# A change to a kernel

A Trainium2 kernel in raw Bass. Each change is traced through the code before it is run; then its result is given, and at the end why.

## The inputs

From the reference program:

~~~python
D_MODEL = 1024
BATCH = 1
SEQ = 1024
DEPTH = 1
DEC_BATCH = 1
DEC_SEQ = 32
PAST_LEN = 1024
CHUNK = 64
D_MIX = D_MODEL
D_RET = D_MIX // 2
H_RET = 4
DK_RET = D_RET // H_RET
DV_RET = DK_RET
D_CONV = D_MIX - D_RET
CONV_W = 3
D_IN = 4 * D_RET + 3 * D_CONV
ROPE_THETA = 10000.0
RMS_EPS = 1e-6
PEER_HEADS = 8
N_KEYS = 128
N_EXPERTS = N_KEYS * N_KEYS
PEER_TOPK = 16
D_KEY = 256
D_KEY_HALF = D_KEY // 2
PEER_BLOCK = 256
kernel_name = "hybrid_retention_shortconv_peer_stream_step"
_drawn_inputs = setup_inputs
def setup_inputs(seed: int = 0) -> dict:
    key = jax.random.key(seed)
    ks = jax.random.split(key, 16)
    nrm = jax.random.normal
    f32 = jnp.float32
    return {
        "x_prompt": nrm(ks[0], (BATCH, SEQ, D_MODEL), f32),
        "x_sample": nrm(ks[1], (DEC_BATCH, DEC_SEQ, D_MODEL), f32),
        "state_ret": nrm(ks[2], (DEPTH, DEC_BATCH, H_RET, DK_RET, DV_RET), f32),
        "state_conv": nrm(ks[3], (DEPTH, DEC_BATCH, CONV_W - 1, D_CONV), f32),
        "norm_mix_g": 1.0 + 0.02 * nrm(ks[4], (DEPTH, D_MODEL), f32),
        "w_in": nrm(ks[5], (DEPTH, D_MODEL, D_IN), f32) * D_MODEL ** -0.5,
        "conv_w": nrm(ks[6], (DEPTH, CONV_W, D_CONV), f32) * CONV_W ** -0.5,
        "w_out": nrm(ks[7], (DEPTH, D_MIX, D_MODEL), f32) * D_MIX ** -0.5,
        "norm_ffn_g": 1.0 + 0.02 * nrm(ks[8], (DEPTH, D_MODEL), f32),
        "peer_wq": nrm(ks[9], (DEPTH, D_MODEL, PEER_HEADS * D_KEY), f32) * D_MODEL ** -0.5,
        "peer_keys1": nrm(ks[10], (DEPTH, PEER_HEADS, N_KEYS, D_KEY_HALF), f32) * D_KEY_HALF ** -0.5,
        "peer_keys2": nrm(ks[11], (DEPTH, PEER_HEADS, N_KEYS, D_KEY_HALF), f32) * D_KEY_HALF ** -0.5,
        "peer_u": nrm(ks[12], (DEPTH, N_EXPERTS, D_MODEL), f32) * D_MODEL ** -0.5,
        "peer_v": nrm(ks[13], (DEPTH, N_EXPERTS, D_MODEL), f32) * PEER_HEADS ** -0.5,
        "norm_final_g": 1.0 + 0.02 * nrm(ks[14], (D_MODEL,), f32),
    }
def setup_inputs(seed=0):
    import zlib
    import numpy as np
    out = dict(_drawn_inputs(seed))
    spreads = {}
    factors = {'norm_ffn_g': 2.89, 'norm_final_g': 2.874}
    for name, (base, spread) in spreads.items():
        noise = np.random.default_rng([zlib.crc32(name.encode()), seed]).standard_normal(out[name].shape)
        drawn = base * np.exp(spread * noise) if base else spread * noise
        out[name] = __import__('jax').numpy.asarray(drawn.astype(out[name].dtype))
    for name, factor in factors.items():
        out[name] = (out[name] * factor).astype(out[name].dtype)
    return out
~~~

## The kernel

This version passes the check below. Parts that the changes do not touch are left out, as marked.

~~~python
from contextlib import ExitStack
import concourse.bass as bass
from concourse import mybir
F32 = mybir.dt.float32
I32 = mybir.dt.int32
U32 = mybir.dt.uint32
ALU = mybir.AluOpType
ACT = mybir.ActivationFunctionType
AX_X = mybir.AxisListType.X
P = 128
D = 1024
KC = D // P
SEQ = 1024
DEC = 32
TOK = SEQ + DEC
TILES = SEQ // P
SAMPLE = TILES
H = 4
RET = H * P
CH = (D - RET) // P
PH = 8
BLK = 2 * PH
NK = 128
TOPK = 16
STEPS = PH * TOPK
QUADS = P // DEC
TOTAL = TILES * STEPS + STEPS // QUADS
RING = 7
BUFFERS = 3
UNIT = 256
RET_UNITS = 4 * RET // UNIT
CONV_UNITS = 3 * CH
EPS = 1e-6
LOWEST = -3.0e38
GROUPS = [(0, 1), (2, 3, 4), (5, 6, 7, SAMPLE)]
# ... lines 36 to 38 left out
RET_EVERY = [4, 3, 3]
# ... lines 40 to 47 left out
LATER_AT = {4: (369, 11), 6: (654, 16), 7: (775, 10), SAMPLE: (856, 9)}
# ... lines 49 to 52 left out
QUADS_IN = 0
def rows_of(t):
    return P if t < SAMPLE else DEC
def group_of(t):
    return [j for j, tiles in enumerate(GROUPS) if t in tiles][0]
def width(j):
    return sum(rows_of(t) for t in GROUPS[j])
def column(t):
    return P * (t - GROUPS[group_of(t)][0])
def place(t):
    return GROUPS[group_of(t)].index(t)
def first_use_at(j):
    return FIRST_USE[j]
# ... lines 66 to 69 left out
def out_at(t):
    j = group_of(t)
    after = mix_at(SAMPLE) + 22 + 10 * place(t) if j == 2 else mix_at(t) + 22
    return max(after, conv_at(j) + CONV_EVERY[j] * CONV_UNITS + 2 + 10 * place(t))
# ... lines 74 to 89 left out
def outs_before_back(t):
    return sum(out_at(u) <= end_of(t) for u in range(TILES + 1))
# ... lines 92 to 98 stand in the diff
def x_turn(t):
    return [x[1:] for x in TURNS].index((t, "x"))
# ... lines 101 to 127 left out
        first, every = LATER_AT[t]
# ... lines 129 to 140 left out
def copied(n):
    return copies_before(PASSES[n][3] + 1)
def scores_before(slot):
    return sum(keys_at(h, t) < slot for h, t in SCORES)
def turns_before(slot):
    return sum(x[0] < slot for x in TURNS)
# ... lines 147 to 166 left out
def use_at(j, kind, unit, t=None):
    return [x[:3] for x in USES[j]].index((kind, unit, t))
# ... lines 169 to 172 left out
def taken_after(j, q):
    kind, _, t, slot = USES[j][q]
    if j == 0 and t == 1:
# ... lines 176 to 182 stand in the diff
def taken(j, q):
    flat = [x[0] for u in USES[:j] for x in u] + [x[0] for x in USES[j][:q + 1]]
    by_act = flat[-1] in ("ret", "C")
    return "act" if by_act else "dve", sum((k in ("ret", "C")) == by_act for k in flat)
# ... lines 187 to 214 left out
def layer_kernel(nc, xT, x, w_ret, w_conv, w_out, wq, keysT, uv, g_mix, g_ffn, g_fin, conv_par,
                 ret_state, cos_sin, decay_p, decay_s, edge_p, edge_s, block_decay, ident, sel, iota,
                 y, out_ret_p, out_ret_s, out_conv_p, out_conv_s):
    with ExitStack() as ctx:
        def sb(name, shape, dt=F32):
            return ctx.enter_context(nc.sbuf_tensor(name, shape, dt))
        def sem(name):
            return ctx.enter_context(nc.semaphore(name))
        wide = max(width(j) for j in range(len(GROUPS)))
        ring = sb("ring", [P, RING, 2 * D])
# ... lines 225 to 229 left out
        conv_out = sb("conv_out", [P, CH, wide])
        conv_tmp = sb("conv_tmp", [P, 2, wide + 4])
        turn = sb("turn", [P, 2 * D])
# ... lines 233 to 235 left out
        pairs_left = sb("pairs_left", [P, 2, 2 * NK])
        top_v = sb("top_v", [P, 2, TOPK])
        top_i = sb("top_i", [P, 2, TOPK], U32)
# ... lines 239 to 243 left out
        pick_f = sb("pick_f", [P, TOPK])
        idx = sb("idx", [P, 5, STEPS], I32)
# ... lines 246 to 248 left out
        xn = sb("xn", [P, 2, D])
# ... lines 250 to 253 left out
        ident_sb = sb("ident_sb", [P, P])
# ... lines 255 to 262 left out
        eps_sb = sb("eps_sb", [P, 1])
# ... lines 264 to 270 stand in the diff
        ret_o = rot[:, 0:H, :]
# ... lines 272 to 274 left out
        pairs = pairs_left[:, 0, :].rearrange("p (i j) -> p i j", i=TOPK)
# ... lines 276 to 281 stand in the diff
        def xnT_of_group(j):
            at = xn_in if j else turn
            return at[:, 0:KC * width(j)].rearrange("p (k c) -> p k c", k=KC)
        def qk_of(t):
            return qkvg[:, t % 3, 0:2 * RET] if t < SAMPLE else x1[:, 2, :]
# ... lines 287 to 294 left out
        def gatedT_of(t):
            return vg_of(t)[:, RET:].rearrange("p (h c) -> p h c", h=H) if t < SAMPLE else gatedT_s[:, :, :]
        def x1_of(t):
            return x1[:, t % 3, :] if t < SAMPLE else vg_of(5)
        def turned_of(t):
            return xn[:, t, :] if t < 2 else qk_of(t) if t < SAMPLE else vg_of(6)
        def scores_of(t, h):
            if t not in LATER:
                return scores[:, :, :]
            if t == 6:
                return qk_of(5 + h // 4)[:, h % 4 * 2 * NK:(h % 4 + 1) * 2 * NK].rearrange("p (s k) -> p s k", s=2)
            at = qkvg[:, 1, :] if t == SAMPLE else turn
# ... lines 307 to 312 stand in the diff
            return qk_of(t)
        def x_of(t):
            return x1_of(t) if residual_stays(t) else qk_of(t)
        def residual_in(eng, t):
            eng.wait_ge(x_in[t], 16)
# ... lines 318 to 320 left out
        x1_ps = ctx.enter_context(nc.psum_tensor("x1_ps", [P, D], F32))
        tp = ctx.enter_context(nc.psum_tensor("tp", [P, 2, 512], F32))
        mm = ctx.enter_context(nc.psum_tensor("mm", [P, 2, 512], F32))
# ... lines 324 to 330 left out
        def query_bank(n, s):
            w = pass_width(n)
# ... lines 333 to 338 stand in the diff
                return qT[:, s * 2 * P:s * 2 * P + w]
            return conv_tmp[:, 0, 0:w] if s else qT[:, 0:w]
        def xnT_of_first():
            return qk_of(0).rearrange("p (k c) -> p k c", k=KC)
        def xnT_of_pass(n):
            j, h, tiles = PASSES[n][:3]
            if tiles == (0,):
                return xnT_of_first()
            at = column(tiles[0])
            return xnT_of_group(j)[:, :, at:at + pass_width(n)]
        consts_in, w_out_in, keys_in, par_in, g_mix_in = (sem("consts_in"), sem("w_out_in"), sem("keys_in"),
                                                          sem("par_in"), sem("g_mix_in"))
# ... lines 351 to 357 stand in the diff
        x_ahead_in = {t: sem(f"x_ahead_in{t}") for t in range(4, TILES + 1)}
        last_ret_in, early_in = sem("last_ret_in"), sem("early_in")
        ret_in = [sem(f"ret_in{u}") for u in range(RING)]
        stream_in = [sem(f"stream_in{b}") for b in range(BUFFERS)]
        x_in = [sem(f"x_in{t}") for t in range(TILES + 1)]
# ... lines 363 to 366 left out
        x_squared, x_rooted, x_scaled = sem("x_squared"), sem("x_rooted"), sem("x_scaled")
        projected, act_took, dve_took = sem("projected"), sem("act_took"), sem("dve_took")
# ... lines 369 to 375 left out
        wout_done, x1_ready, x1_squared, xn_ready = (sem("wout_done"), sem("x1_ready"), sem("x1_squared"),
                                                     sem("xn_ready"))
        xnT_ready, xnT_copied = sem("xnT_ready"), sem("xnT_copied")
        queried, query_copied, keyed, keyed_copied = (sem("queried"), sem("query_copied"), sem("keyed"),
                                                      sem("keyed_copied"))
# ... lines 381 to 403 left out
        def started(*generators):
            return [[g, FIRST - 1] for g in generators]
        def bc(ap, axis, n):
            ap = ap.unsqueeze(axis)
            shape = list(ap.shape)
            shape[axis] = n
            return ap.broadcast_to(shape)
# ... lines 411 to 421 left out
        def _(sp):
# ... lines 423 to 433 stand in the diff
                        sp.dma_start(par[:, :, :], conv_par).then_inc(par_in, 16)
                for i in range(2):
                    sp.dma_start(last_ret[i], w_ret[RING][:, i * D:(i + 1) * D]).then_inc(last_ret_in, 16)
# ... lines 437 to 454 left out
            def used(i):
                kind, j, n = STREAM[i][2:]
# ... lines 457 to 463 stand in the diff
                    t, i = n
                    q = use_at(0, "ChB"[(2 * i + 1) % 3], 2 * i + 1, 1 if i >= CONV_UNITS // 4 else t)
# ... lines 466 to 515 left out
            def load_x(t):
                n = rows_of(t)
                rows = slice(t * P, t * P + n)
                if residual_stays(t):
# ... lines 520 to 526 stand in the diff
                    wait(sp, xn_placed, t - 4)
# ... lines 528 to 530 left out
                sp.dma_start(x1_of(t)[0:n, :], x[rows, :]).then_inc(x_in[t], 16)
# ... lines 532 to 564 left out
        def _(pool):
            for g in range(TOTAL):
                t, k = tile_of(g)
                if t == SAMPLE:
# ... lines 569 to 574 stand in the diff
                if g >= RING:
                    pool.wait_ge(slot_free, g - RING + 1)
                else:
                    pool.wait_ge(projected, use_at(0, "ret", g, 1) + 1)
                rows = idx[:, QUADS_IN if t == SAMPLE else t % 5, k:k + 1]
                pool.indirect_dma_start(ring[:, g % RING, :], None, uv,
# ... lines 581 to 588 stand in the diff
                n, r = rows_of(t), t
# ... lines 590 to 592 left out
                wait(act, x1_ready, (0, 1, GROUPS[2][0])[group_of(t)])
# ... lines 594 to 603 left out
            def projection(j):
                for q, (kind, unit, t, slot) in enumerate(USES[j]):
# ... lines 606 to 610 left out
                    if kind == "C":
# ... lines 612 to 617 left out
                        act.activation(gate_c[:, 0:w], bank[:, 0:w], ACT.Copy).then_inc(act_took, 1)
                        continue
                    n, at = rows_of(t), (unit % 4) * UNIT
                    if unit in (0, 4):
                        wait(act, x1_ready, GROUPS[j][0])
                        if t == SAMPLE and unit:
# ... lines 624 to 629 stand in the diff
                at = mix_at(t)
                yield at
                act.wait_ge(act_took, taken(j, use_at(j, "ret", RET_UNITS - 1, t))[1])
# ... lines 633 to 637 left out
                for i in range(2):
                    act.wait_ge(qkT_ready, 2 * r + i + 1)
                    act.activation(qkT[:, i * H:(i + 1) * H, 0:n],
                                   tp[:, i, :].rearrange("p (h c) -> p h c", h=H)[:, :, 0:n],
                                   ACT.Copy).then_inc(qkT_copied, 1)
                yield at + 16
# ... lines 644 to 650 stand in the diff
            def out(t):
                n, r, j = rows_of(t), t, group_of(t)
                at = out_at(t)
                yield at + 10
# ... lines 655 to 661 stand in the diff
                    act.activation(stat[:, 7:8], stat[:, 6:7], ACT.Identity, bias=eps_sb[:, :],
                                   scale=1.0 / D).then_inc(first_squared, 1)
                    yield FIRST_ROOT
                    act.wait_ge(x1_ready, 1)
                    act.wait_ge(first_squared, 2)
# ... lines 667 to 678 left out
                act.activation(stat[0:n, root:root + 1], stat[0:n, root:root + 1], ACT.Sqrt, bias=eps_sb[0:n, :],
                               scale=1.0 / D).then_inc(x1_squared, 1)
            def turn_round(c):
                slot, t, of = TURNS[c]
# ... lines 683 to 698 stand in the diff
                    act.wait_ge(silu_done, sum(mix_at(t) < copy_at(m) for t in range(TILES + 1)))
                    w = pass_width(m)
                    if m == 0:
                        for s in range(2):
                            act.wait_ge(queried, s + 1)
                            act.activation(queryT(m, s), query_bank(m, s), ACT.Copy).then_inc(query_copied, 1)
                        continue
                    act.wait_ge(queried, 2 * (m + 1))
                    act.wait_ge(first_keyed, 2)
                    wait(act, keyed, score(h, tiles[0]) - 1)
                    if w <= 2 * P:
                        act.activation(qT[:, :].rearrange("p (s c) -> p s c", s=2)[:, :, 0:w],
                                       mm[:, PASSES[m][5], :].rearrange("p (s c) -> p s c", s=2)[:, :, 0:w],
                                       ACT.Copy).then_inc(query_copied, 1)
                    else:
                        for s in range(2):
                            act.activation(queryT(m, s), query_bank(m, s), ACT.Copy).then_inc(query_copied, 1)
            def score_copies():
                for c, (h, t) in enumerate(SCORES):
                    if c == 0:
                        continue
                    n = rows_of(t)
                    yield scores_at(h, t)
                    act.wait_ge(keyed, c)
                    if t not in LATER:
                        wait(act, scores_read, prompt(h, t))
                    scored = tp[0:n, c % 2, 0:2 * NK].rearrange("p (s k) -> p s k", s=2)
                    if PASSES[pass_of(h, t)][2] == (0,):
                        act.wait_ge(first_rooted, 1)
                        act.activation(scores_of(t, h), scored, ACT.Copy, scale=stat[:, 5:6]).then_inc(keyed_copied, 1)
                        continue
                    act.activation(scores_of(t, h)[0:n, :, :], scored, ACT.Copy).then_inc(keyed_copied, 1)
            def exponentials():
                for t, first, last in GATES:
                    n = rows_of(t)
                    yield choose_at(last, t) + 6
                    act.wait_ge(exp_in, pick(last, t) + 1)
                    g = gate[0:n, t % 5, first * TOPK:(last + 1) * TOPK]
                    if (t, last) == (0, 0):
                        act.wait_ge(first_rooted, 1)
                        act.activation(g, g, ACT.Exp, scale=stat[:, 5:6]).then_inc(exp_done, 1)
                        continue
                    act.activation(g, g, ACT.Exp).then_inc(exp_done, 1)
            def quads():
                yield QUADS_AT
                y_stored(act, 6)
                act.wait_ge(xn_ready, SAMPLE + 1)
                for q in range(QUADS):
                    act.activation(xn[q * DEC:(q + 1) * DEC, SAMPLE % 2, :], turned_of(SAMPLE)[0:DEC, :],
                                   ACT.Copy).then_inc(quads_xn, 1)
            def finish(t):
# ... lines 750 to 767 left out
                act.activation(xn[0:n, t % 2, :], x1_ps[0:n, :], ACT.Square,
                               accum_out=stat[0:n, 6:7]).then_inc(sum_squared, 1)
                yield sum_root_at(t)
                act.wait_ge(sum_squared, 2 * t + 1)
                act.activation(stat[0:n, 6:7], stat[0:n, 6:7], ACT.Sqrt, bias=eps_sb[0:n, :],
                               scale=1.0 / D).then_inc(sum_squared, 1)
            programs = started(*[finish(t) for t in range(TILES + 1)],
# ... lines 775 to 781 stand in the diff
                act.wait_ge(dotted, g + 1)
                d = dots[:, g % RING:g % RING + 1]
# ... lines 784 to 792 left out
                act.activation(w, d, ACT.Copy,
                               scale=gate[:, QUADS_IN if t == SAMPLE else t % 5, k:k + 1]).then_inc(weighed, 1)
                act.wait_ge(weighed, g + 1)
                v = ring[:, g % RING, D:2 * D]
                act.activation(v, v, ACT.Copy, scale=w).then_inc(scaled, 1)
                advance(programs, g)
            for slot in range(TOTAL, LAST + 1):
                advance(programs, slot)
        @block.tensor
# ... lines 802 to 808 stand in the diff
                    return None
                if kind == "wq" and j < 2:
                    pe.wait_ge(early_in, 16 * (j + 1))
                    return turn[:, :]
                if kind == "wq" and j == 2:
                    pe.wait_ge(early_in, 64)
# ... lines 815 to 818 left out
            def projection(j):
                xnj = xn_of_group(j)
                w = width(j)
                for q, (kind, unit, t, slot) in enumerate(USES[j]):
# ... lines 823 to 834 left out
                    if kind == "ret":
                        if t == GROUPS[j][0] or j == 0:
                            weight = item_in("ret", j, unit, t)
                            if weight is None:
                                weight = [last_ret[k // 4][:, k % 4 * UNIT:(k % 4 + 1) * UNIT] for k in range(KC)]
                            else:
                                weight = [weight[:, k * UNIT:(k + 1) * UNIT] for k in range(KC)]
                        n, at = rows_of(t), column(t)
                        for k in range(KC):
# ... lines 844 to 849 stand in the diff
                        if j == 0:
                            pe.wait_ge(xnT_copied, 2 * x_turn(t) + 2)
# ... lines 852 to 857 stand in the diff
                            if unit % 2 == 0:
                                item = item_in("conv", j, unit // 2)
                            columns = slice(0, w)
# ... lines 861 to 868 stand in the diff
                at = mix_at(t)
# ... lines 870 to 890 left out
                for h in range(H):
                    yield at + 9 + h
                    v = vg_of(t)[0:n, h * P:(h + 1) * P]
                    pe.matmul(mm[0:n, 0, h * P:(h + 1) * P], decayed_of(t)[0:n, h, 0:n], v, start=True, stop=True)
# ... lines 895 to 901 stand in the diff
                ins.then_inc(gatedT_ready, 1)
            def w_out_of(j, k):
                if k < KEPT:
                    return w_out_sb[:, k, :]
                if j == 0:
                    return parked[k - KEPT]
                return item_in("wout", j, (k - KEPT) // 2)[:, k % 2 * D:(k % 2 + 1) * D]
            def out(t):
                n, r, j = rows_of(t), t, group_of(t)
                at = out_at(t)
                for k in range(KC):
                    yield at + k
                    if k == 0:
                        pe.wait_ge(gatedT_copied, r + 1)
                        pe.wait_ge(dve_took, taken_all(j)[1])
                        wait(pe, x1_ready, r)
                        wait(pe, y_ready, sums_before_out(t))
                    lhsT = gatedT_of(t)[:, k, 0:n] if k < H else conv_out[:, k - H, column(t):column(t) + n]
                    for i in range(2):
                        ins = pe.matmul(x1_ps[0:n, i * 512:(i + 1) * 512], lhsT,
# ... lines 922 to 941 stand in the diff
                if of == "xn":
                    pe.wait_ge(xn_ready, t + 1)
                wait(pe, xnT_copied, 2 * c)
                scores_left_tp(scores_before(slot))
                retained = [t0 for t0 in range(TILES + 1) if mix_at(t0) + 15 <= slot]
                if retained:
# ... lines 948 to 969 stand in the diff
                        pe.wait_ge(dve_took, by_dve)
                    if pass_width(m) > 2 * P:
                        by_act, by_dve = taken_all(j)
                        pe.wait_ge(act_took, by_act)
                        pe.wait_ge(dve_took, by_dve)
# ... lines 975 to 991 stand in the diff
                            ins = pe.matmul(query_bank(m, s), weight[s][:, k, :], xnT_of_pass(m)[:, k, :],
                                            start=(k == 0), stop=(k == KC - 1))
                        ins.then_inc(queried, 1)
# ... lines 995 to 998 left out
            def scoring():
                for c, (h, t) in enumerate(SCORES):
# ... lines 1001 to 1006 stand in the diff
                            pe.matmul(tp[:, s, 0:NK], queryT(m, s), keys_sb[:, s, :],
                                      start=True, stop=True).then_inc(first_keyed, 1)
                        continue
                    pe.wait_ge(query_copied, copied(m))
                    pe.wait_ge(xnT_copied, 2 * turns_before(keys_at(h, t)))
# ... lines 1012 to 1018 left out
                    ins.then_inc(keyed, 1)
# ... lines 1020 to 1026 stand in the diff
            def back(t):
                n = rows_of(t)
                yield end_of(t) + 1
                if t < SAMPLE:
                    pe.wait_ge(sum_copied, t + 1)
                pe.wait_ge(x1_ready, outs_before_back(t))
                wait(pe, y_ready, t)
                total_T = sum_T[t] if t < SAMPLE else folded_T
                for c in range(KC):
                    if t == SAMPLE and c % 4 == 0:
# ... lines 1037 to 1043 stand in the diff
                               *[turn_round(c) for c in range(len(TURNS))], queries(), scoring())
            for slot in range(FIRST, 0):
# ... lines 1046 to 1071 left out
        def _(dve):
            done = [0]
            def op(ins):
                ins.then_inc(dve_op, 1)
                done[0] += 1
            def settle():
                dve.wait_ge(dve_op, done[0])
            dve.memset(eps_sb[:, :], EPS).then_inc(eps_set, 1)
            dve.memset(state_p[:, :, :], 0.0).then_inc(state_set, 1)
            op(dve.memset(new_tail[:, :, 0, :], 0.0))
# ... lines 1082 to 1087 stand in the diff
                for i in range(2):
                    cols = slice(i * D // 2, (i + 1) * D // 2)
                    dve.tensor_scalar(x_hat_of(t)[0:n, cols], x_of(t)[0:n, cols], stat[0:n, 9:10], None,
# ... lines 1091 to 1098 stand in the diff
                    dve.wait_ge(xnT_ready, 2 * c + i + 1)
                    dve.tensor_tensor(xn_of_group(j)[:, i * 4:(i + 1) * 4, column(t):column(t) + n],
                                      tp[:, i, :].rearrange("p (h c) -> p h c", h=4)[:, :, 0:n],
                                      bc(g_mix_sb[:, i * 4:(i + 1) * 4], 2, n), ALU.mult).then_inc(xnT_copied, 1)
# ... lines 1103 to 1151 left out
            def retention(t):
# ... lines 1153 to 1215 left out
                dve.scalar_tensor_tensor(o, o, 0.5, g.rearrange("p (h c) -> p h c", h=H),
                                         ALU.mult, ALU.mult).then_inc(gated, 1)
            def out(t):
                n, r, j = rows_of(t), t, group_of(t)
                at = out_at(t)
# ... lines 1221 to 1244 stand in the diff
                yield x1_root_at(t) + 1
# ... lines 1246 to 1271 left out
            def first_choice():
                yield choose_at(0, 0)
                half = TOPK // 2
                few = left[:, 0:half * half]
                few_hot = pairs_left[:, 0, 0:2 * half * half]
                for s in range(2):
                    dve.wait_ge(first_keyed, s + 1)
                    values, scored = top_v[:, s, 0:half], tp[:, s, 0:NK]
                    op(dve.max(values, scored))
# ... lines 1281 to 1286 stand in the diff
                op(dve.tensor_copy(top_f[:, 1, 0:half], top_i[:, 1, 0:half]))
# ... lines 1288 to 1301 left out
                op(dve.tensor_tensor(few4, few4, bc(top_f[:, :, 0:half], 1, half), ALU.mult))
# ... lines 1303 to 1309 stand in the diff
                    dve.wait_ge(first_read, s + 1)
# ... lines 1311 to 1391 left out
            def quads():
                yield QUADS_AT
                steps = STEPS // QUADS
                dve.wait_ge(chosen, PH * (TILES + 1))
                dve.wait_ge(gate_ready, len(GATES))
                for q in range(QUADS):
                    rows, cols = slice(q * DEC, (q + 1) * DEC), slice(q * steps, (q + 1) * steps)
                    dve.tensor_copy(idx[rows, QUADS_IN, 0:steps], idx[0:DEC, SAMPLE % 5, cols]).then_inc(quads_idx, 1)
                    dve.tensor_copy(gate[rows, QUADS_IN, 0:steps], gate[0:DEC, SAMPLE % 5, cols]).then_inc(quads_gate, 1)
# ... lines 1401 to 1443 left out
    half = P // 2
# ... lines 1445 to 1449 left out
    scale = P ** -0.5
# ... lines 1451 to 1472 left out
    w_ret = by_chunk[:, :, 0:4 * RET].reshape(KC, P, -1, UNIT).transpose(2, 1, 0, 3).reshape(-1, P, KC * UNIT)
# ... lines 1474 to 1485 left out
        g_mix=a(norm_mix_g)[0].reshape(KC, P).T,
# ... lines 1487 to 1509 left out
~~~

## The check

Each version is built for the chip and then run in the instruction-level simulator with its race detector on. The run must end, and the outputs must be finite and agree with the reference within bounds. A version can fail by a data race, a semaphore race, a deadlock, NaN or inf, wrong values, a read of memory that it has not written, or a refusal by the build. The simulator fills memory that was never written with NaN and refuses most reads of bytes that still belong to an earlier tile.

## Change 1, to the kernel above

~~~diff
--- before.py
+++ after.py
@@ -92,7 +92,7 @@
 def sums_before_out(t):
     return sum(end_of(u) < out_at(t) for u in range(TILES + 1))
 TURNS = [(x_turn_at(t), t, "x") for t in range(TILES + 1)]
-TURNS += [(out_at(0) + 10, 0, "first"), (33, 0, "xn"), (out_at(1) + 13, 1, "xn")]
+TURNS += [(33, 0, "xn"), (out_at(1) + 13, 1, "xn")]
 for j in range(1, len(GROUPS)):
     TURNS += [(out_at(GROUPS[j][-1]) + 12 + 3 * place(t), t, "xn") for t in GROUPS[j]]
 TURNS.sort()
@@ -176,7 +176,7 @@
         return 16 if slot == -139 else 1
     return RET_EVERY[j] if kind == "ret" else CONV_EVERY[j]
 def ret_step(slot, k):
-    return 0 if slot > -139 or k < 4 else 15
+    return 0 if slot > -139 or k < 1 else 15
 def taken_at(slot):
     kinds = [x[0] in ("ret", "C") for x in USES[0] if x[3] < slot]
     return sum(kinds), len(kinds) - sum(kinds)
@@ -264,7 +264,7 @@
         g_mix_sb = sb("g_mix_sb", [P, KC])
         par = sb("par", [P, CH, 5])
         new_tail = sb("new_tail", [P, CH, 2, 2])
-        stat = sb("stat", [P, 14 + TILES + 1])
+        stat = sb("stat", [P, 14 + TILES + 2])
         rot = turn[:, 0:D].rearrange("p (g c) -> p g c", g=2 * H)
         swap = turn[:, D:2 * D].rearrange("p (g c) -> p g c", g=2 * H)
         qkT = swap
@@ -276,6 +276,9 @@
         left = pairs_left[:, 1, :]
         hot = pairs_left[:, :, :].rearrange("p a b -> p (a b)")
         sum_T = [xn[:, t % 2, :].rearrange("p (k t) -> p k t", k=KC) for t in range(TILES + 1)]
+        first_rstd = stat[:, 14 + TILES + 1:14 + TILES + 2]
+        first_hat = xn[:, 0, :].rearrange("p (k c) -> p k c", k=KC)
+        ones, rstd_diag = pairs_left[:, 0, 0:P], pairs_left[:, 0, P:2 * P]
         folded_T = xn[:, 1, 0:KC * DEC].rearrange("p (k t) -> p k t", k=KC)
         def xn_of_group(j):
             return xn_in[:, 0:KC * width(j)].rearrange("p (k c) -> p k c", k=KC)
@@ -307,6 +310,7 @@
             return at[:, h * 2 * NK:(h + 1) * 2 * NK].rearrange("p (s k) -> p s k", s=2)
         last_ret = [g_fin_sb[:, :], x1[:, 2, :]]
         parked = [qkvg[:, 2, 0:D], qkvg[:, 2, D:], xn_in[:, KC * width(0):KC * width(0) + D], xn[:, 1, :]]
+        FIRST_PARTS = [(0, D // 2), (D // 2, 3 * D // 4), (3 * D // 4, D)]
         def cs_of(t):
             return state_s[:, 0:2, :] if t == 1 else cs_sb[:, :, :]
         def x_hat_of(t):
@@ -333,6 +337,10 @@
             if n == 0 and s:
                 return x1_ps[:, 0:w]
             return mm[:, PASSES[n][5], s * 2 * P:s * 2 * P + w] if w <= 2 * P else mm[:, s, 0:w]
+        def first_out_bank(i):
+            return [x1_ps[:, 0:D // 2], x1_ps[:, D // 2:3 * D // 4], mm[:, 1, 0:D // 4]][i]
+        def first_turn_bank(i):
+            return [tp[:, 0, :], tp[:, 1, 0:D // 4], mm[:, 1, D // 4:D // 2]][i]
         def queryT(n, s):
             w = pass_width(n)
             if w <= 2 * P:
@@ -351,7 +359,10 @@
         ident_in, g_ffn_in, g_fin_in = sem("ident_in"), sem("g_ffn_in"), sem("g_fin_in")
         eps_set, root_table = sem("eps_set"), sem("root_table")
         state_set, warmed = sem("state_set"), sem("warmed")
-        x1_half, first_squared, xn_half = sem("x1_half"), sem("first_squared"), sem("xn_half")
+        x1_part, first_squared, xn_part = sem("x1_part"), sem("first_squared"), sem("xn_part")
+        ret_half_in = sem("ret_half_in")
+        first_turned, first_copied = sem("first_turned"), sem("first_copied")
+        best_first, first_row, first_hat_ready = sem("best_first"), sem("first_row"), sem("first_hat_ready")
         first_keyed, first_read, chosen_first = sem("first_keyed"), sem("first_read"), sem("chosen_first")
         first_rooted = sem("first_rooted")
         last_table = sem("last_table")
@@ -423,11 +434,12 @@
             def load_first():
                 yield FIRST
                 sp.dma_start(x1[:, 0, :], x[0:P, :]).then_inc(x_in[0], 16)
-                for u in range(RING):
+                for i in range(2):
+                    sp.dma_start(ring[:, 0, i * D:(i + 1) * D], w_ret[0][:, i * D:(i + 1) * D]).then_inc(ret_in[0] if i else ret_half_in, 16)
+                for u in range(1, RING):
                     sp.dma_start(ring[:, u, :], w_ret[u]).then_inc(ret_in[u], 16)
-                    if u == 1:
+                    if u == 3:
                         sp.dma_start(x1[:, 1, :], x[P:2 * P, :]).then_inc(x_in[1], 16)
-                    if u == 3:
                         sp.dma_start(cs_sb[:, :, :], cos_sin[0:P, :, :]).then_inc(cs_in, 16)
                         for dst, src in CONSTS:
                             sp.dma_start(dst, src).then_inc(consts_in, 16)
@@ -457,7 +469,7 @@
                 if kind == "wq":
                     return pass_end(j) - 1, queried, 2 * (j + 1)
                 if kind == "wout":
-                    return out_at(GROUPS[j][-1]) + KC, wout_done, GROUPS[j][-1] + 2
+                    return out_at(GROUPS[j][-1]) + KC, wout_done, GROUPS[j][-1] + 3
                 if kind == "ret":
                     q = use_at(j, "ret", n, GROUPS[j][-1])
                 elif j == 0:
@@ -520,7 +532,7 @@
                     return
                 if t == SAMPLE:
                     yield out_at(5) + KC + 2
-                    sp.wait_ge(wout_done, 5 + 2)
+                    sp.wait_ge(wout_done, 5 + 3)
                 elif t in (4, 7):
                     yield end_of(t - 4) + 2
                     sp.wait_ge(sum_started, sums_before_x1(t))
@@ -569,6 +581,8 @@
                     if k == 0:
                         pool.wait_ge(quads_idx, QUADS)
                 elif g == 0:
+                    pool.wait_ge(best_first, 1)
+                elif g == 1:
                     pool.wait_ge(chosen_first, 1)
                 elif k % TOPK == (TOPK // 2 if t == 0 and k < TOPK else 0):
                     pool.wait_ge(chosen, pick(k // TOPK, t) + 1)
@@ -581,8 +595,8 @@
                                         bass.IndirectOffsetOnAxis(ap=rows, axis=0)).then_inc(landed[g % RING], 16)
         @block.scalar
         def _(act):
+            act.dma_start(g_mix_sb[:, :], g_mix).then_inc(g_mix_in, 16)
             act.dma_start(ident_sb[:, :], ident).then_inc(ident_in, 16)
-            act.dma_start(g_mix_sb[:, :], g_mix).then_inc(g_mix_in, 16)
             act.wait_ge(eps_set, 1)
             act.activation(stat[:, 8:9], eps_sb[:, :], ACT.Sqrt).then_inc(root_table, 1)
             def norm(t):
@@ -624,6 +638,11 @@
                             act.wait_ge(sum_started, 4)
                             act.wait_ge(xn_placed, 2)
                     dst = qk_of(t) if unit < 4 else vg_of(t)
+                    if t == 0:
+                        act.wait_ge(x_scaled, 1)
+                        act.activation(dst[:, at:at + UNIT], bank[:, 0:UNIT], ACT.Copy,
+                                       scale=first_rstd).then_inc(act_took, 1)
+                        continue
                     act.activation(dst[0:n, at:at + UNIT], bank[0:n, 0:UNIT], ACT.Copy).then_inc(act_took, 1)
             def retention(t):
                 n, r, j = rows_of(t), t, group_of(t)
@@ -644,7 +663,7 @@
                 act.wait_ge(ret_squared, r + 1)
                 act.activation(stat[0:n, 0:H], stat[0:n, 0:H], ACT.Sqrt, bias=eps_sb[0:n, :],
                                scale=1.0 / P).then_inc(ret_rooted, 1)
-                yield at + 20 if t else out_at(0) - 1
+                yield at + 20 if t else out_at(0) - 6
                 act.wait_ge(gatedT_ready, r + 1)
                 act.activation(gatedT_of(t)[:, :, 0:n], mm[:, 0, :].rearrange("p (h c) -> p h c", h=H)[:, :, 0:n],
                                ACT.Copy).then_inc(gatedT_copied, 1)
@@ -655,7 +674,7 @@
                 if r == 0:
                     half = D // 2
                     junk = vg_of(t)[:, 0:RET]
-                    act.wait_ge(x1_half, 1)
+                    act.wait_ge(x1_part, 1)
                     act.activation(junk, x1_of(t)[:, 0:half], ACT.Square,
                                    accum_out=stat[:, 6:7]).then_inc(first_squared, 1)
                     act.wait_ge(first_squared, 1)
@@ -683,16 +702,18 @@
                 n = rows_of(t)
                 if of == "x":
                     return
-                if of == "xn":
-                    dst = xnT_of_group(group_of(t))[:, :, column(t):column(t) + n]
-                else:
-                    dst = xnT_of_first()
+                dst = xnT_of_group(group_of(t))[:, :, column(t):column(t) + n]
                 for i in range(2):
                     yield slot + 2 + i
                     act.wait_ge(xnT_ready, 2 * c + i + 1)
                     act.activation(dst[:, i * 4:(i + 1) * 4, :],
                                    tp[:, i, :].rearrange("p (h c) -> p h c", h=4)[:, :, 0:n],
                                    ACT.Copy).then_inc(xnT_copied, 1)
+            def first_turn():
+                yield out_at(0) + 11
+                for i, (a, b) in enumerate(FIRST_PARTS):
+                    act.wait_ge(first_turned, i + 1)
+                    act.activation(qk_of(0)[:, a:b], first_turn_bank(i), ACT.Copy).then_inc(first_copied, 1)
             def queries():
                 for m, (j, h, tiles, *_) in enumerate(PASSES):
                     yield copy_at(m)
@@ -775,7 +796,7 @@
                                *[norm(t) for t in range(TILES + 1)], *[projection(j) for j in range(len(GROUPS))],
                                *[stage(t) for t in range(TILES + 1) for stage in (retention, out)],
                                *[turn_round(c) for c in range(len(TURNS))],
-                               queries(), score_copies(), exponentials(), quads())
+                               first_turn(), queries(), score_copies(), exponentials(), quads())
             for slot in range(FIRST, 0):
                 advance(programs, slot)
             for g in range(TOTAL):
@@ -802,7 +823,7 @@
         def _(pe):
             def item_in(kind, j, n, t=None):
                 if kind == "ret" and j == 0 and n < RING:
-                    pe.wait_ge(ret_in[n], 16)
+                    pe.wait_ge(ret_half_in if (n, t) == (0, 0) else ret_in[n], 16)
                     return ring[:, n, :]
                 if kind == "ret" and j == 0:
                     pe.wait_ge(last_ret_in, 32)
@@ -844,6 +865,8 @@
                             yield slot + (ret_step(slot, k) if j == 0 and t else k // 3)
                             if k in (0, KC // 2):
                                 pe.wait_ge(xnT_copied, 2 * x_turn(t) + 1 + k // (KC // 2))
+                            if (j, unit, t, k) == (0, 0, 0, KC // 2):
+                                pe.wait_ge(ret_in[0], 16)
                             ins = pe.matmul(bank[0:n, 0:UNIT], xnj[:, k, at:at + n], weight[k],
                                             start=(k == 0), stop=(k == KC - 1))
                     else:
@@ -852,6 +875,8 @@
                             again = t and unit < CONV_UNITS // 2
                             item = item_in("conv", 0, (1 if again else 0, unit // 2))
                             columns = slice(t * P, (t + 1) * P)
+                            if t == 0:
+                                pe.wait_ge(first_hat_ready, 1)
                         else:
                             if unit == 0:
                                 pe.wait_ge(xnT_copied, 2 * x_turn(GROUPS[j][-1]) + 2)
@@ -861,8 +886,9 @@
                         item4 = item.rearrange("p (u k n) -> p u k n", u=2, k=KC)
                         for k in range(KC):
                             yield slot + (k // 3 if j or t == 0 else 0)
+                            moving = first_hat[:, k, :] if (j, t) == (0, 0) else xnj[:, k, columns]
                             ins = pe.matmul(bank[:, 0:columns.stop - columns.start], item4[:, unit % 2, k, :],
-                                            xnj[:, k, columns], start=(k == 0), stop=(k == KC - 1))
+                                            moving, start=(k == 0), stop=(k == KC - 1))
                     ins.then_inc(projected, 1)
             def retention(t):
                 n, r, j = rows_of(t), t, group_of(t)
@@ -895,7 +921,7 @@
                     pe.matmul(tp[0:n, 0, h * P:(h + 1) * P], qkT[:, h, 0:n], state_of(t)[:, h, :], start=True, stop=True)
                     ins = pe.matmul(tp[:, 1, h * P:(h + 1) * P], k_dec_of(t)[0:n, h, :], v, start=True, stop=True)
                 ins.then_inc(ret_ready, 1)
-                yield at + 18 if t else out_at(0) - 2
+                yield at + 18 if t else out_at(0) - 7
                 pe.wait_ge(gated, r + 1)
                 for h in range(H):
                     ins = pe.transpose(mm[:, 0, h * P:h * P + n], ret_o[0:n, h, :], ident_sb[0:n, 0:n])
@@ -922,20 +948,49 @@
                                         w_out_of(j, k)[:, i * 512:(i + 1) * 512], start=(k == 0), stop=(k == KC - 1))
                 ins.then_inc(wout_done, 1)
             def first_out():
+                weight = turn[:, :].rearrange("p (b k n) -> p b k n", b=2, k=KC)
+                def part(i):
+                    a, b = FIRST_PARTS[i]
+                    for k in range(KC):
+                        if i == 0 and k == H:
+                            pe.wait_ge(dve_took, taken(0, use_at(0, "B", CONV_UNITS - 1, 0))[1])
+                        lhsT = gatedT_of(0)[:, k, :] if k < H else conv_out[:, k - H, 0:P]
+                        ins = pe.matmul(first_out_bank(i), lhsT, w_out_of(0, k)[:, a:b],
+                                        start=(k == 0), stop=(k == KC - 1))
+                    ins.then_inc(wout_done, 1)
+                def turned(i):
+                    a, b = FIRST_PARTS[i]
+                    pe.wait_ge(xn_part, i + 1)
+                    for k in range(a // P, b // P):
+                        ins = pe.transpose(first_turn_bank(i)[:, k * P - a:(k + 1) * P - a],
+                                           turned_of(0)[:, k * P:(k + 1) * P], ident_sb[:, :])
+                    ins.then_inc(first_turned, 1)
+                def query(i):
+                    a, b = FIRST_PARTS[i]
+                    pe.wait_ge(first_copied, i + 1)
+                    for s in range(2):
+                        for k in range(a // P, b // P):
+                            ins = pe.matmul(query_bank(0, s), weight[:, s, k, :], xnT_of_first()[:, k, :],
+                                            start=(k == 0), stop=(k == KC - 1))
+                        if i == 2:
+                            ins.then_inc(queried, 1)
                 yield out_at(0)
                 pe.wait_ge(w_out_in, 16 * (1 + len(parked)))
                 pe.wait_ge(gatedT_copied, 1)
-                pe.wait_ge(dve_took, taken(0, use_at(0, "B", CONV_UNITS - 1, 0))[1])
-                for i in range(2):
-                    for k in range(KC):
-                        lhsT = gatedT_of(0)[:, k, :] if k < H else conv_out[:, k - H, 0:P]
-                        ins = pe.matmul(x1_ps[:, i * 512:(i + 1) * 512], lhsT,
-                                        w_out_of(0, k)[:, i * 512:(i + 1) * 512], start=(k == 0), stop=(k == KC - 1))
-                    ins.then_inc(wout_done, 1)
+                part(0)
+                part(1)
+                turned(0)
+                part(2)
+                turned(1)
+                pe.wait_ge(early_in, 16)
+                query(0)
+                turned(2)
+                query(1)
+                query(2)
             def turn_round(c):
                 slot, t, of = TURNS[c]
                 n = rows_of(t)
-                src = x_hat_of(t) if of == "x" else turned_of(t)
+                src = x1_of(0) if c == 0 else x_hat_of(t) if of == "x" else turned_of(t)
                 yield slot
                 if c == 0:
                     pe.wait_ge(ident_in, 16)
@@ -948,22 +1003,21 @@
                     pe.wait_ge(ret_squared, max(retained) + 1)
                 for i in range(2):
                     yield slot + i
-                    if of == "x":
+                    if c == 0:
+                        pe.wait_ge(x_in[0], 16)
+                    elif of == "x":
                         pe.wait_ge(x_scaled, 2 * t + i + 1)
-                    if of == "first":
-                        pe.wait_ge(xn_half, i + 1)
                     for k in range(4 * i, 4 * i + 4):
                         ins = pe.transpose(tp[:, i, k % 4 * P:k % 4 * P + n], src[0:n, k * P:(k + 1) * P],
                                            ident_sb[0:n, 0:n])
                     ins.then_inc(xnT_ready, 1)
             def queries():
                 for m, (j, h, tiles, slot, pace, _) in enumerate(PASSES):
+                    if m == 0:
+                        continue
                     yield slot
-                    pe.wait_ge(xnT_copied, 2 * turns_before(slot) - (m == 0))
-                    if m == 0:
-                        pe.wait_ge(keys_in, 16)
-                    else:
-                        pe.wait_ge(query_copied, copied(m - 1))
+                    pe.wait_ge(xnT_copied, 2 * turns_before(slot))
+                    pe.wait_ge(query_copied, copied(m - 1))
                     if j == 0 and m in (2, 3):
                         by_act, by_dve = taken_at(0)
                         pe.wait_ge(act_took, by_act)
@@ -975,17 +1029,6 @@
                     item = item_in("wq", m, h)
                     weight = last_ret if item is None else [item[:, s * D:(s + 1) * D] for s in range(2)]
                     weight = [w.rearrange("p (k n) -> p k n", k=KC) for w in weight]
-                    if m == 0:
-                        for half in range(2):
-                            if half:
-                                pe.wait_ge(xnT_copied, 2 * turns_before(slot))
-                            for s in range(2):
-                                for k in range(half * KC // 2, (half + 1) * KC // 2):
-                                    ins = pe.matmul(query_bank(m, s), weight[s][:, k, :], xnT_of_pass(m)[:, k, :],
-                                                    start=(k == 0), stop=(k == KC - 1))
-                                if half:
-                                    ins.then_inc(queried, 1)
-                        continue
                     for s in range(2):
                         for k in range(KC):
                             yield slot + (KC * s + k) // pace
@@ -1001,6 +1044,7 @@
                     n, m = rows_of(t), pass_of(h, t)
                     yield keys_at(h, t)
                     if c == 0:
+                        pe.wait_ge(keys_in, 16)
                         pe.wait_ge(xnT_copied, 2 * turns_before(keys_at(h, t)))
                         for s in range(2):
                             pe.wait_ge(query_copied, s + 1)
@@ -1020,7 +1064,7 @@
             def warm_up():
                 yield FIRST
                 pe.wait_ge(state_set, 1)
-                for i in range(6):
+                for i in range(4):
                     ins = pe.matmul(tp[:, 1, :], state_p[:, 0, :], state_p[:, :, :].rearrange("p h c -> p (h c)"),
                                     start=True, stop=True)
                 ins.then_inc(warmed, 1)
@@ -1037,7 +1081,11 @@
                         pe.wait_ge(folded, c // 4 + 1)
                     ins = pe.transpose(x1_ps[0:n, c * P:(c + 1) * P], total_T[:, c, :], ident_sb[:, :])
                 ins.then_inc(sum_back, 1)
-            programs = started(warm_up(), *[back(t) for t in range(TILES + 1)],
+            def rstd_row():
+                yield first_use_at(0) + 2 * RET_EVERY[0] - 1
+                pe.wait_ge(x_scaled, 2)
+                pe.matmul(x1_ps[:, 0:P], ones, rstd_diag, start=True, stop=True).then_inc(first_row, 1)
+            programs = started(warm_up(), rstd_row(), *[back(t) for t in range(TILES + 1)],
                                *[projection(j) for j in range(len(GROUPS))],
                                *[retention(t) for t in range(TILES + 1)],
                                first_out(), *[out(t) for t in range(1, TILES + 1)],
@@ -1082,6 +1130,27 @@
             def norm(t):
                 n, r, j, c = rows_of(t), t, group_of(t), x_turn(t)
                 yield x_turn_at(t) - 1
+                if r == 0:
+                    op(dve.memset(ones, 1.0))
+                    for i in range(2):
+                        if i == 0:
+                            dve.wait_ge(g_mix_in, 16)
+                        dve.wait_ge(xnT_ready, i + 1)
+                        dve.tensor_tensor(xn_of_group(0)[:, i * 4:(i + 1) * 4, 0:P],
+                                          tp[:, i, :].rearrange("p (h c) -> p h c", h=4),
+                                          bc(g_mix_sb[:, i * 4:(i + 1) * 4], 2, P), ALU.mult).then_inc(xnT_copied, 1)
+                    dve.wait_ge(x_rooted, 1)
+                    dve.reciprocal(first_rstd, stat[:, 10:11]).then_inc(x_scaled, 1)
+                    dve.wait_ge(x_scaled, 1)
+                    dve.wait_ge(ident_in, 16)
+                    settle()
+                    dve.tensor_scalar(rstd_diag, ident_sb[:, :], first_rstd, None, ALU.mult).then_inc(x_scaled, 1)
+                    yield first_use_at(0) + 2 * RET_EVERY[0]
+                    dve.wait_ge(first_row, 1)
+                    dve.wait_ge(xnT_copied, 2)
+                    dve.tensor_tensor(first_hat, xn_of_group(0)[:, :, 0:P], bc(x1_ps[:, 0:P], 1, KC),
+                                      ALU.mult).then_inc(first_hat_ready, 1)
+                    return
                 dve.wait_ge(x_rooted, r + 1)
                 op(dve.reciprocal(stat[0:n, 9:10], stat[0:n, 10 + place(t):11 + place(t)]))
                 settle()
@@ -1091,8 +1160,6 @@
                                       ALU.mult).then_inc(x_scaled, 1)
                 for i in range(2):
                     yield x_turn_at(t) + 2 + i
-                    if r == 0 and i == 0:
-                        dve.wait_ge(g_mix_in, 16)
                     wait(dve, projected, USES_BEFORE[j])
                     if j > 1:
                         dve.wait_ge(queried, 2 * passes_before(first_use_at(j)))
@@ -1221,24 +1288,24 @@
                 yield at + 9
                 if r == 0:
                     x1t = x1_of(t)
-                    for i in range(2):
-                        cols = slice(i * D // 2, (i + 1) * D // 2)
+                    for i, (a, b) in enumerate(FIRST_PARTS):
+                        cols = slice(a, b)
                         dve.wait_ge(wout_done, i + 1)
-                        dve.tensor_tensor(x1t[:, cols], x1t[:, cols], x1_ps[:, cols],
-                                          ALU.add).then_inc(x1_ready if i else x1_half, 1)
+                        dve.tensor_tensor(x1t[:, cols], x1t[:, cols], first_out_bank(i),
+                                          ALU.add).then_inc(x1_ready if i == 2 else x1_part, 1)
                         if i == 0:
                             dve.wait_ge(g_ffn_in, 16)
-                        dve.wait_ge(x1_ready if i else x1_half, 1)
+                        dve.wait_ge(x1_ready if i == 2 else x1_part, 1 if i == 2 else i + 1)
                         dve.tensor_tensor(turned_of(t)[:, cols], x1t[:, cols], g_ffn_sb[:, cols],
-                                          ALU.mult).then_inc(xn_half, 1)
+                                          ALU.mult).then_inc(xn_part, 1)
                     yield FIRST_ROOT
                     dve.wait_ge(x1_squared, 2)
                     dve.reciprocal(stat[:, 5:6], stat[:, 4:5]).then_inc(first_rooted, 1)
                     dve.wait_ge(first_rooted, 1)
-                    dve.wait_ge(xnT_ready, 2 * TURNS.index((out_at(0) + 10, 0, "first")) + 2)
+                    dve.wait_ge(first_turned, 3)
                     dve.tensor_scalar(turned_of(t), turned_of(t), stat[:, 5:6], None, ALU.mult).then_inc(xn_ready, 1)
                     return
-                dve.wait_ge(wout_done, r + 2)
+                dve.wait_ge(wout_done, r + 3)
                 residual_in(dve, t)
                 x1t = x1_of(t)[0:n, :]
                 dve.tensor_tensor(x1t, x1t, x1_ps[0:n, :], ALU.add).then_inc(x1_ready, 1)
@@ -1281,6 +1348,10 @@
                     settle()
                     op(dve.max_index(top_i[:, s, 0:half], values, scored))
                 settle()
+                op(dve.scalar_tensor_tensor(pick_f[:, 0:1], top_i[:, 0, 0:1], float(NK), top_i[:, 1, 0:1],
+                                            ALU.mult, ALU.add))
+                settle()
+                dve.tensor_copy(idx[:, 0, 0:1], pick_f[:, 0:1]).then_inc(best_first, 1)
                 op(dve.tensor_tensor(few.rearrange("p (i j) -> p i j", i=half), bc(top_v[:, 0, 0:half], 2, half),
                                      bc(top_v[:, 1, 0:half], 1, half), ALU.add))
                 op(dve.tensor_single_scalar(top_f[:, 0, 0:half], top_i[:, 0, 0:half], float(NK), ALU.mult))
@@ -1303,7 +1374,7 @@
                 settle()
                 op(dve.tensor_reduce(pick_f[:, 0:half], few_hot.rearrange("p (k b) -> p k b", k=half), AX_X, ALU.add))
                 settle()
-                dve.tensor_copy(idx[:, 0, 0:half], pick_f[:, 0:half]).then_inc(chosen_first, 1)
+                dve.tensor_copy(idx[:, 0, 1:half], pick_f[:, 1:half]).then_inc(chosen_first, 1)
                 for s in range(2):
                     values, scored, rest = top_v[:, s, :], tp[:, s, 0:NK], left[:, s * NK:(s + 1) * NK]
                     dve.match_replace(rest, values[:, 0:8], scored, LOWEST).then_inc(first_read, 1)
~~~

### Trace

1. The hunks, in the diff's order.
 - `TURNS` loses `(out_at(0) + 10, 0, "first")`; `ret_step` leaves only k = 0 at slot -139.
 - `stat` widens to 24 columns; `first_rstd`, `first_hat` (`xn[:, 0]`), and `ones`/`rstd_diag` (`pairs_left[:, 0]`) are new views.
 - `FIRST_PARTS`, `first_out_bank` and `first_turn_bank` split tile 0's output over `x1_ps`, `tp` and `mm[:, 1]`.
 - Semaphores are renamed or added: `x1_part`, `xn_part`, `ret_half_in`, `first_turned`, `first_copied`, `best_first`, `first_row`, `first_hat_ready`.
 - SP splits ring item 0 in two and moves the load of x tile 1; `wout_done` waits rise by one.
 - Pool waits `best_first` at g = 0 and `chosen_first` at g = 1.
 - ACT scales tile 0's ret units by `first_rstd`, copies `gatedT` earlier, and gains `first_turn`.
 - PE transposes raw x for turn 0, gains `rstd_row`, and runs `first_out` as one chain that includes the m = 0 queries.
 - DVE `norm(0)`, `out(0)` and `first_choice` are rewritten.

2. Columns of `stat`: TILES = 8, so the width is 24 and `first_rstd` is 23:24. The old width was 23, so column 23 is fresh. DVE's reciprocal writes it with `x_scaled` at 1; ACT waits for 1 and DVE waits for 1 before `rstd_diag`. Every partition is written. Closed.

3. Does `x_scaled` still count two per tile? The reciprocal gives 1 and the `rstd_diag` product gives 2. Later turns wait `2 * t + i + 1`, so tile 1 waits for 3 and 4, from its own two writes. `xnT_copied` also gets two from `norm(0)`, and `xnT_ready` two from turn 0. The removed turn took its four increments and its index away together, and the remaining waits take their indices from `TURNS`.

4. Is the algebra right? Tile 0's columns of `xn_of_group(0)` now hold x·g_mix. A ret unit has tokens on its output partitions, so ACT's [P,1] scale multiplies each row by its own rstd. Conv has tokens on the free axis, so it needs a row. `ones.T @ rstd_diag` gives `out[m, n] = rstd[n]` on all 128 partitions, which is broadcast over k. `first_hat` is [P, 8, 128] and conv indexes it by k. The values agree.

5. Who writes `ones` before PE reads it? The memset goes through `op`, `settle()` precedes `rstd_diag`, and PE waits `x_scaled` 2. `ident_in` and `x_rooted` are also waited for. DVE reads `x1_ps` after `first_row`, and its own `xnT_copied` is waited to 2 before `first_hat`. The operands are one PSUM and one SBUF tensor, within the Trainium skill's PSUM limit of one PSUM tensor input to a VectorE instruction. PE waits `first_hat_ready` in conv before later writing `x1_ps`.

6. Could `first_hat` be overwritten while conv reads it? The next visible writer is `turned_of(0)`, also `xn[:, 0, :]`. DVE writes it only after `wout_done` 1, and part 0 follows all conv matmuls of tile 0 through its `dve_took` wait at k = 4. The Trainium skill (PSUM page) says matmul writes land in issue order. `x_hat_of` is `qk_of`, so tile 1's hat is elsewhere. The scratch output of ACT's `norm` is left out.

7. Ring item 0: columns 0:1024 increment `ret_half_in`, columns 1024:2048 increment `ret_in[0]`. With UNIT = 256, k = 0..3 read the first half and k = 4 waits `ret_in[0]` 16. Tile 1 also waits `ret_in[0]`, after PE passed the half wait. One DMA feeds each semaphore.

8. Do the banks of `first_out` collide? Part 0 is `x1_ps` bank 0, part 1 its bank 1 columns 0:256, part 2 `mm` bank 1 columns 0:256. DVE adds part 0 while PE writes the other two, in different banks. Turned 0 goes to `tp` bank 0, turned 1 to `tp` bank 1, turned 2 to `mm` bank 1 columns 256:512. Turned 2 waits `xn_part` 3, which follows DVE's read of part 2. Offsets: k = 4,5 less 512 give 0:256; k = 6,7 less 768 give 0:256. Disjoint in time and in place.

9. Query of pass 0: s = 1 uses `x1_ps[:, 0:128]`, whose add is finished by `xn_part` 1, implied by `first_copied` 1. s = 0 uses `mm[:, PASSES[0][5], 0:128]`. With 1 there it would overlap part 2 before DVE reads it; with 0 it is bank 0, last read by the `gatedT` copy that `gatedT_copied` covers. `PASSES` is left out, so that bank rests on an unseen line. The two open groups lie in different banks, and the accumulation starts at k = 0 and ends at k = 7 across the three calls.

10. Waits that went with the old "first" turn: `ret_squared`, `xnT_copied` and the scores wait on `tp`. Tile 0's `ret_squared` precedes `ret_rooted`, `gated`, `gatedT_copied`. DVE's earlier reads of `tp` come before `xn_part` on its strict FIFO queue. No first scores exist yet. `keys_in` moved into `scoring`, `early_in` into `first_out`. Nothing visible is lost.

11. Counts: `wout_done` is 3 after tile 0, so tile r reaches r + 3, as DVE and SP now wait. `x1_part` reaches 2, with DVE waiting 1 then 2; `x1_ready` gets 1 from part 2; `xn_part` and `first_turned` reach 3. The overwrite of `turned_of(0)` waits `first_turned` 3. ACT's first half square needs columns 0:512 only, given by `x1_part` 1.

12. Does PE block itself? All of `first_out` runs at `out_at(0)` and needs DVE at +9 and ACT at +11. A DVE or ACT take before those slots that needs PE work issued after `out_at(0)` would close a cycle. The unit at -139 has its take 16 slots later and its k >= 1 matmuls 15 slots later, shaped around this gap. The same question holds for `rstd_row` against conv's first slot. The slot tables are left out; no printed line makes a cycle.

13. `best_first`: `top_i[0]*128 + top_i[1]` of the two best keys is the best pair, and a positive rstd does not change the order. `settle()` covers `max_index` and the write of `pick_f`. Column 0 of `idx` is written once and 1:8 later, so Pool's gather at g = 0 reads other bytes. At g = 1 `chosen_first` covers the rest. The later reduce rewrites `pick_f[:, 0]` behind the copy on the same in-order engine, several settles away.

14. Weighing: the riskiest new access is part 2 in `mm` bank 1 next to the queries in `mm`, closed by `xn_part` 3 for the transposes and by the pass's bank only through an unseen constant. Slot order is the second doubt. The printed counts, views and orders all close, so the forecast is a pass.

Verdict before the run: it passes the check (chance of passing: 73 in 100).

### Result

The version passed the check. It also gave the right result on a Trainium2 chip.

## Why change 1 passed

A near version failed with a semaphore race:

~~~text
SemaphoreRace: PE (I-11925) waits for semaphore $132 ret_in0 >= 16, which can be met by SP (I-53) (incremented it to 16) and also by SP (I-54) (incremented it to 32): on hardware the wait may pass after either.
~~~

From that version to this one:

~~~diff
--- before.py
+++ after.py
@@ -361,4 +361,5 @@
         state_set, warmed = sem("state_set"), sem("warmed")
         x1_part, first_squared, xn_part = sem("x1_part"), sem("first_squared"), sem("xn_part")
+        ret_half_in = sem("ret_half_in")
         first_turned, first_copied = sem("first_turned"), sem("first_copied")
         best_first, first_row, first_hat_ready = sem("best_first"), sem("first_row"), sem("first_hat_ready")
@@ -435,5 +436,5 @@
                 sp.dma_start(x1[:, 0, :], x[0:P, :]).then_inc(x_in[0], 16)
                 for i in range(2):
-                    sp.dma_start(ring[:, 0, i * D:(i + 1) * D], w_ret[0][:, i * D:(i + 1) * D]).then_inc(ret_in[0], 16)
+                    sp.dma_start(ring[:, 0, i * D:(i + 1) * D], w_ret[0][:, i * D:(i + 1) * D]).then_inc(ret_in[0] if i else ret_half_in, 16)
                 for u in range(1, RING):
                     sp.dma_start(ring[:, u, :], w_ret[u]).then_inc(ret_in[u], 16)
@@ -823,5 +824,5 @@
             def item_in(kind, j, n, t=None):
                 if kind == "ret" and j == 0 and n < RING:
-                    pe.wait_ge(ret_in[n], 16 if n or t == 0 else 32)
+                    pe.wait_ge(ret_half_in if (n, t) == (0, 0) else ret_in[n], 16)
                     return ring[:, n, :]
                 if kind == "ret" and j == 0:
@@ -866,5 +867,5 @@
                                 pe.wait_ge(xnT_copied, 2 * x_turn(t) + 1 + k // (KC // 2))
                             if (j, unit, t, k) == (0, 0, 0, KC // 2):
-                                pe.wait_ge(ret_in[0], 32)
+                                pe.wait_ge(ret_in[0], 16)
                             ins = pe.matmul(bank[0:n, 0:UNIT], xnj[:, k, at:at + n], weight[k],
                                             start=(k == 0), stop=(k == KC - 1))
~~~

The easiest place to break is the split load of ring item 0. SP now issues two DMAs into `ring[:, 0, :]`, and PE wants to start after the first one. The line that keeps this right is `.then_inc(ret_in[0] if i else ret_half_in, 16)`: each half has its own semaphore. PE waits `ret_half_in` 16 before k = 0 of unit 0, tile 0, and `ret_in[0]` 16 at k = `KC // 2`. Weight k sits at columns 256k, so k = 0..3 read 0:1024 and k = 4..7 read 1024:2048. Tile 1 waits `ret_in[0]`, later on the same PE queue, so both halves are covered.

The near version put both halves on `ret_in[0]` and waited 16, then 32. Its message says the wait for 16 "can be met by SP (I-53)" and "also by SP (I-54)". The deciding rule is in the message and in the Trainium skill's DMA page: two DMAs in flight on one semaphore can fill a count together, because each engine posts its own increment, so 16 need not mean that the first half landed. No chip run of the near version is shown.

The trace in hindsight. The forecast was right. Step 7 decided it: "One DMA feeds each semaphore." holds for both halves, and it recounts the columns correctly. False: step 8's "DVE adds part 0 while PE writes the other two". `first_out` issues `part(2)` after `turned(0)`, which waits `xn_part` 1, and that follows DVE's add of part 0, so only part 1 can be written during the add; the banks are still disjoint. Unsupported: step 13's "several settles away". One `settle()` is printed just before the later reduce, and the lines between it and the copy from `pick_f[:, 0:1]` are partly left out, so the number cannot be counted. Step 9's `PASSES` bank, step 12's slot order and step 6's ACT scratch rested on left-out lines; the pass settles all three for the simulator, and the right result on the chip agrees for that run.

To carry over. When one load is split so that a consumer can start on the first part, check that each increment a wait does not count is on another semaphore, or is ordered after that wait or after the increments it counts, and that every later reader is ordered after all the parts that it reads.
